# A change to a kernel

A Trainium2 kernel in raw Bass. Each change is traced through the code before it is run; then its result is given, and at the end why.

## The inputs

From the reference program:

~~~python
D_MODEL = 2048
BATCH = 1
SEQ = 256
DEPTH = 2
PLE_DIM = 256
D_A = D_MODEL // 2
A_GROUPS = 8
CONV_A_WIDTH = 31
D_B = D_MODEL // 2
RG_HEADS = 8
RG_HEAD_DIM = D_B // RG_HEADS
CONV_B_WIDTH = 4
RG_C = 8.0
SB_HEADS = 16
SB_HEAD_DIM = D_MODEL // SB_HEADS
BLOCK_Q = 128
D_FF = 4 * D_MODEL
N_EVEN = (DEPTH + 1) // 2
N_ODD = DEPTH // 2
EPS = 1e-6
D_IN_REC = 2 * D_A + 2 * D_B
kernel_name = "hybrid_conformer_rglru_stickbreaking_trunk"
_drawn_inputs = setup_inputs
def setup_inputs(seed: int = 0) -> dict:
    key = jax.random.key(seed)
    ks = jax.random.split(key, 32)
    f32 = jnp.float32
    nrm = lambda k, shape, fan_in: jax.random.normal(k, shape, f32) * (fan_in ** -0.5)
    gain = lambda k, shape: 1.0 + 0.05 * jax.random.normal(k, shape, f32)
    small = lambda k, shape: 0.02 * jax.random.normal(k, shape, f32)
    a_c = jax.random.uniform(ks[16], (N_EVEN, D_B), f32, 0.9, 0.999)
    a0 = a_c ** (1.0 / RG_C)
    rg_lambda = jnp.log(a0) - jnp.log1p(-a0)
    return {
        "x": jax.random.normal(ks[0], (BATCH, SEQ, D_MODEL), f32),
        "p": jax.random.normal(ks[1], (DEPTH, BATCH, SEQ, PLE_DIM), f32),
        "norm_mix_g": gain(ks[2], (DEPTH, D_MODEL)),
        "norm_mlp_g": gain(ks[3], (DEPTH, D_MODEL)),
        "norm_ple_g": gain(ks[4], (DEPTH, D_MODEL)),
        "norm_f_g": gain(ks[5], (D_MODEL,)),
        "w_in_rec": nrm(ks[6], (N_EVEN, D_MODEL, D_IN_REC), D_MODEL),
        "conv_a_w": nrm(ks[7], (N_EVEN, CONV_A_WIDTH, D_A), CONV_A_WIDTH),
        "conv_a_b": small(ks[8], (N_EVEN, D_A)),
        "ln_a_g": gain(ks[9], (N_EVEN, D_A)),
        "ln_a_b": small(ks[10], (N_EVEN, D_A)),
        "conv_b_w": nrm(ks[11], (N_EVEN, CONV_B_WIDTH, D_B), CONV_B_WIDTH),
        "conv_b_b": small(ks[12], (N_EVEN, D_B)),
        "w_rg_a": nrm(ks[13], (N_EVEN, RG_HEADS, RG_HEAD_DIM, RG_HEAD_DIM), RG_HEAD_DIM),
        "b_rg_a": small(ks[14], (N_EVEN, D_B)),
        "w_rg_x": nrm(ks[15], (N_EVEN, RG_HEADS, RG_HEAD_DIM, RG_HEAD_DIM), RG_HEAD_DIM),
        "b_rg_x": small(ks[17], (N_EVEN, D_B)),
        "rg_lambda": rg_lambda,
        "w_out_rec": nrm(ks[18], (N_EVEN, D_A + D_B, D_MODEL), D_A + D_B),
        "w_qkv": nrm(ks[19], (N_ODD, D_MODEL, 3 * D_MODEL), D_MODEL),
        "w_o_attn": nrm(ks[20], (N_ODD, D_MODEL, D_MODEL), D_MODEL),
        "w_mlp_up": nrm(ks[21], (DEPTH, D_MODEL, D_FF), D_MODEL),
        "w_mlp_down": nrm(ks[22], (DEPTH, D_FF, D_MODEL), D_FF),
        "w_ple_proj": nrm(ks[23], (DEPTH, PLE_DIM, D_MODEL), PLE_DIM),
        "w_ple_gate": nrm(ks[24], (DEPTH, D_MODEL, D_MODEL), D_MODEL),
    }
def setup_inputs(seed=0):
    import zlib
    import numpy as np
    out = dict(_drawn_inputs(seed))
    spreads = {}
    factors = {'norm_ple_g': 7.326, 'conv_a_b': 3.157, 'ln_a_b': 6.832, 'b_rg_a': 52.824, 'b_rg_x': 29.04}
    for name, (base, spread) in spreads.items():
        noise = np.random.default_rng([zlib.crc32(name.encode()), seed]).standard_normal(out[name].shape)
        drawn = base * np.exp(spread * noise) if base else spread * noise
        out[name] = __import__('jax').numpy.asarray(drawn.astype(out[name].dtype))
    for name, factor in factors.items():
        out[name] = (out[name] * factor).astype(out[name].dtype)
    return out
~~~

## The kernel

This version passes the check below. Parts that the changes do not touch are left out, as marked.

~~~python
from contextlib import ExitStack
import concourse.bass as bass
from concourse import mybir
P = 128
D = 2048
T = 256
DA = D // 2
DB = D // 2
CA = 31
CB = 4
DH = 128
NT = D // P
NG = D // T
NRAW = 4
NSPL = 8
EPS = 1e-6
PAD_A = CA - 1
PAD_B = CB - 1
XRP = PAD_B + T + 1
ALU = mybir.AluOpType
ACT = mybir.ActivationFunctionType
F32 = mybir.dt.float32
F32R = mybir.dt.float32r
AX_X = mybir.AxisListType.X
G_REC, C_REC = 0, 2
C_RG = 16
G_GLU, C_GLU = 8, 34
G_OUTB, C_OUTB = 16, 66
G_PLE0, C_PLE0 = 24, 82
G_OUTA, C_OUTA = 32, 87
G_MLP0, C_MLP0 = 40, 103
G_GATE0, C_GATE0 = 104, 359
G_QKV, C_QKV = 112, 391
G_PLE1, C_PLE1 = 136, 487
G_OUT1, C_OUT1 = 144, 492
G_MLP1, C_MLP1 = 152, 524
G_GATE1, C_GATE1 = 216, 780
# ... lines 38 to 50 stand in the diff
def pool_adds(pair, k):
    return pair * (TAPS_POOL - 1) + max(k, 1)
LAM_STEPS = 17
OUT_PIECES = ((0, 2), (2, 6), (6, 11), (11, 16))
SUMMED = tuple(k for k in range(C_GLU + 17, C_PLE0, 2) if (k - C_GLU - 17) % 8 < 6)
def cuts(m):
    return m - sum(1 for k in SUMMED if k < m)
def sums(m):
    return sum(1 for k in SUMMED if k < m and k % NSPL == m % NSPL)
GAIN = 0
CONV_A_W = GAIN + 7 * NT
CONV_A_B = CONV_A_W + 8 * CA
LN_G = CONV_A_B + 8
LN_B = LN_G + 8
CONV_B_W = LN_B + 8
CONV_B_B = CONV_B_W + 8 * CB
RG_BA = CONV_B_B + 8
RG_BX = RG_BA + 8
LAMBDA = RG_BX + 8
NPAR = LAMBDA + 8
def trunk(nc, xT, pT, par, w_in, w_rg_a, w_rg_x, w_out, w_qkv, w_o, w_up, w_down, w_proj, w_gate, outT):
    with ExitStack() as ctx:
        def sb(name, shape, dt=F32):
            return ctx.enter_context(nc.sbuf_tensor(name, shape, dt))
        def sem(name):
            return ctx.enter_context(nc.semaphore(name))
        raw = sb("raw", [P, NRAW, 4, 256])
        spl = sb("spl", [P, NSPL, 4, 2, 256], F32R)
        h = sb("h", [P, NT, T])
        cross = sb("cross", [P, 2, T])
        tv = sb("tv", [P, 2, T])
        nacc = sb("nacc", [P, T])
        rB = sb("rB", [P, T])
# ... lines 84 to 94 left out
        XA = sb("XA", [P, NT, 2, T], F32R)
        with nc.sbuf_tensor("glu", [P, 8, PAD_A + T], F32) as glu, \
                nc.sbuf_tensor("xrp", [P, 2, XRP], F32) as xrp, \
                nc.sbuf_tensor("rest", [P, 8 * 2 * T - 8 * (PAD_A + T) - 2 * XRP], F32) as rest, \
                nc.sbuf_tensor("rg", [P, 8, 2, T], F32) as rg:
            prod = rest[:, 0:NPROD * T].rearrange("p (k n) -> p k n", k=NPROD)
        XB = sb("XB", [P, NT, 2, T], F32R)
        with nc.sbuf_tensor("qk0", [P, 2, 2, 2, T], F32R) as qk0, nc.sbuf_tensor("v0", [P, 2, 2, T], F32R) as v0, \
                nc.sbuf_tensor("te", [P, 2, 384], F32) as te:
            pass
        pp = sb("pp", [P, NT, T])
        with nc.sbuf_tensor("wrg", [P, 2, 4, 2, 256], F32R) as wrg:
            pass
        with nc.sbuf_tensor("mlt", [P, 8, T], F32) as mlt, nc.sbuf_tensor("dec", [P, 8, T], F32) as dec:
            pass
        with nc.sbuf_tensor("y", [P, 8, T], F32) as y, nc.sbuf_tensor("y2", [P, T], F32) as y2, \
                nc.sbuf_tensor("dg", [P, NDG, P], F32) as dg, nc.sbuf_tensor("ident", [P, P], F32) as ident:
            pass
        qk1 = sb("qk1", [P, 2, 2, 2, T], F32R)
        v1 = sb("v1", [P, 2, 2, T], F32R)
# ... lines 115 to 118 left out
        Z = ctx.enter_context(nc.psum_tensor("Z", [P, 2, 512], F32))
# ... lines 120 to 130 left out
        first_lo = sem("first_lo")
        half_done = sem("half_done")
        half_cross = sem("half_cross")
        half_step = sem("half_step")
        half_scaled = sem("half_scaled")
        half_sig = sem("half_sig")
        half_h = sem("half_h")
        half_sq = sem("half_sq")
        ident_ready = sem("ident_ready")
        rstd_spread = sem("rstd_spread")
        consts_ready = sem("consts_ready")
        cross_copied = sem("cross_copied")
        sum_ready = sem("sum_ready")
        res_ready = sem("res_ready")
        sq_ready = sem("sq_ready")
        res_hi = sem("res_hi")
        sq_folded = sem("sq_folded")
        res_tiles = sem("res_tiles")
        nacc_clear = sem("nacc_clear")
        stat_ready = sem("stat_ready")
        root_ready = sem("root_ready")
        rstd_ready = sem("rstd_ready")
        up_relu = sem("up_relu")
        up_sq = sem("up_sq")
        up_hi = sem("up_hi")
        up_tiles = sem("up_tiles")
        gate_scaled = sem("gate_scaled")
        gate_sig = sem("gate_sig")
        gate_mul = sem("gate_mul")
# ... lines 160 to 165 stand in the diff
        ln_sum = sem("ln_sum")
        dg_ready = sem("dg_ready")
        dg_used = sem("dg_used")
        conv_taken = sem("conv_taken")
        xr_step = sem("xr_step")
        xr_hi = sem("xr_hi")
        xr_tiles = sem("xr_tiles")
        gr_scaled = sem("gr_scaled")
        gr_ready = sem("gr_ready")
        rg_done = sem("rg_done")
        rg_act = sem("rg_act")
        rg_vec = sem("rg_vec")
        ln_part = sem("ln_part")
        ln_stat = sem("ln_stat")
        ln_act = sem("ln_act")
        ln_vec = sem("ln_vec")
        qk_scaled = sem("qk_scaled")
        qk_hi = sem("qk_hi")
        qk_split = sem("qk_split")
        z_ready = sem("z_ready")
        z_abs = sem("z_abs")
        z_exp = sem("z_exp")
        z_log = sem("z_log")
        soft_raw = sem("soft_raw")
        soft_ready = sem("soft_ready")
        soft_hi = sem("soft_hi")
        soft_split = sem("soft_split")
        logw_ready = sem("logw_ready")
        logw_cut = sem("logw_cut")
# ... lines 195 to 210 left out
        def counts(base, turns):
            return base > 0 or not isinstance(turns, int)
        def crossed(g):
            return g - (32 if g >= G_MLP0 else 0) - (8 if g >= G_OUT1 else 0)
        def lo_there(engine, m, it):
            if m in SUMMED:
                engine.wait_ge(lo_summed[m % NSPL], 16 * sums(m) + 16)
            elif counts(m + 1, it):
# ... lines 219 to 221 left out
        def par_col(c):
            return params[:, bass.ds(c, 1)]
        def gain(n, t):
            return par_col(t + (GAIN + n * NT))
        block = ctx.enter_context(nc.Block())
        @block.sync
        def _(sp):
# ... lines 229 to 231 left out
            def load_group(m, it, w, col, row0=0, rows=(0, 4, 8, 12)):
                for j, r in enumerate(rows):
# ... lines 234 to 295 left out
            for j, w in enumerate((w_rg_a, w_rg_x)):
# ... lines 297 to 325 left out
            for q, (t0, t1) in enumerate(OUT_PIECES):
# ... lines 327 to 331 left out
        def _(pool):
# ... lines 333 to 336 left out
            pool.memset(glu[:, :, 0:PAD_A], 0.0)
# ... lines 338 to 341 left out
            pool.affine_select(out=tl[:, 0, P:2 * P], in_=tl[:, 0, 0:P], compare_op=ALU.is_ge, fill=0.0, base=0,
                               pattern=[[-1, P]], channel_multiplier=1)
            pool.affine_select(out=ident[:, :], in_=y2[:, 0:P], compare_op=ALU.is_equal, fill=0.0, base=0,
                               pattern=[[-1, P]], channel_multiplier=1)
            pool.affine_select(out=mask[:, :], in_=tl[:, 1, 0:P], compare_op=ALU.is_gt, fill=0.0, base=0,
                               pattern=[[1, P]], channel_multiplier=-1).then_inc(consts_ready, 1)
            for n, m in enumerate(SUMMED):
# ... lines 349 to 353 left out
                for k in range(max(1, turn * TAPS_POOL // 3), (turn + 1) * TAPS_POOL // 3):
                    pool.wait_ge(prod_ready, pair * TAPS_POOL + k + 1)
                    o = y[:, 2 * pair, :]
                    if k == 1:
                        pool.tensor_tensor(o, prod[:, prod_slot(pair, 0), :], prod[:, prod_slot(pair, 1), :],
                                           ALU.add).then_inc(pool_step, 1)
                    else:
                        pool.wait_ge(pool_step, pool_adds(pair, k - 1))
                        pool.tensor_tensor(o, o, prod[:, prod_slot(pair, k), :], ALU.add).then_inc(pool_step, 1)
# ... lines 363 to 370 left out
            pool.affine_select(out=tl[:, 1, 0:P], in_=tl[:, 0, 0:P], compare_op=ALU.is_equal, fill=0.0, base=0,
                               pattern=[[-1, P]], channel_multiplier=1).then_inc(ident_ready, 1)
        @block.tensor
        def _(pe):
# ... lines 375 to 415 left out
            def small_gemm(g, m, x, tiles, rows, mid=None):
                pe.wait_ge(sum_ready, g - 1 if g == G_GLU else g - 2 if g - G_GLU < 3 else g - 3)
                for j, row in enumerate(rows):
# ... lines 419 to 429 left out
            def gemm(g, gi, m, it, x, tiles=None, rows=(0, 4, 8, 12), tokens_out=False, mid=None, releases=1, sums=None):
                if sums is not None:
                    pe.wait_ge(sum_ready, sums)
                elif counts(g - 1, gi):
                    pe.wait_ge(sum_ready, gi + (g - 1))
                for j, row in enumerate(rows):
# ... lines 436 to 453 left out
            def stats(n, columns=False):
# ... lines 455 to 457 left out
                mm = pe.matmul(Z[:, 0, 0:256], onesD[:, :], nacc[:, :], start=True, stop=True)
                if columns:
                    for t in range(2):
                        mm = pe.matmul(Z[:, 0, 256 + t:257 + t], nacc[:, t * P:(t + 1) * P], onesD[:, 0:1],
# ... lines 462 to 479 left out
            def scores(pr, i, s):
# ... lines 481 to 484 left out
                for e in range(2):
                    for kt, cols, qs in ((0, slice(0, 256), slice(0, 256)), (1, slice(256, 384), slice(P, 256))):
                        kc = slice(kt * P, (kt + 1) * P)
                        for n, (kh, qh) in enumerate(((0, 0), (0, 1), (1, 0))):
                            mm = pe.matmul(Z[:, e, cols], k[:, e, kh, kc], q[:, e, qh, qs],
                                           start=(n == 0 and kt == 0), stop=False, skip_group_check=True)
                mm.then_inc(z_ready, 1)
            def suffix_sums(pr, i):
                pe.wait_ge(soft_split, i * 2 + (pr + 1))
                for e in range(2):
                    for hl in range(2):
                        pe.matmul(Z[:, e, 0:384], ngtri[:, :], ws[:, e, hl, 0:384],
                                  start=False, stop=False, skip_group_check=True)
                        mm = pe.matmul(Z[:, e, P:256], ngone[:, :], ws[:, e, hl, 256:384],
                                       start=False, stop=(hl == 1), skip_group_check=True)
                mm.then_inc(logw_ready, 1)
            def values(pr, i, s):
# ... lines 502 to 506 left out
                for e in range(2):
                    hc = slice(e * P, (e + 1) * P)
                    for kt, cols, wc in ((0, slice(0, 256), slice(0, 256)), (1, slice(P, 256), slice(256, 384))):
                        for n, (vh, wh) in enumerate(((0, 0), (0, 1), (1, 0))):
# ... lines 511 to 540 left out
            def by_halves(g, m, x):
                b = 2 * (g % 2)
                pe.wait_ge(sum_ready, g - 1)
                for o in range(2):
                    c = slice(o * P, (o + 1) * P)
                    for j in range(4):
# ... lines 547 to 555 left out
                        else:
                            for q in range(4):
                                for n, (wh, xh) in enumerate(((0, 0), (0, 1), (1, 0))):
# ... lines 559 to 562 left out
            def last_stats():
                pe.wait_ge(sq_folded, 111)
                for t in range(2):
                    pe.matmul(Z[:, 0, t:t + 1], nacc[:, t * P:(t + 1) * P], onesD[:, 0:1],
                              start=(t == 0), stop=False, skip_group_check=True)
                pe.wait_ge(half_sq, 2)
                for t in range(2):
                    mm = pe.matmul(Z[:, 0, t:t + 1], tv[:, 1, t * P:(t + 1) * P], onesD[:, 0:1],
# ... lines 571 to 602 left out
            def rg_head(pair, j):
# ... lines 604 to 607 left out
                B, x = (Z, O)[pair % 2][:, j, :], XB[:, 8 + 2 * pair + j, :, :]
                for a in range(2):
                    w = wrg[:, a, pair, :, j * P:(j + 1) * P]
                    for n, (wh, xh) in enumerate(((0, 0), (0, 1), (1, 0))):
                        mm = pe.matmul(B[:, a * T:(a + 1) * T], w[:, wh, :], x[:, xh, :], start=(a == 0 and n == 0),
# ... lines 613 to 619 left out
            rg_head(0, 1)
            gemm(G_REC + 5, 0, C_REC + 20, 0, XA)
            rg_head(1, 0)
            rg_head(1, 1)
            gemm(G_REC + 6, 0, C_REC + 24, 0, XA)
            rg_head(2, 0)
            rg_head(2, 1)
            gemm(G_REC + 7, 0, C_REC + 28, 0, XA)
            rg_head(3, 0)
            rg_head(3, 1)
            def conv(pair, part, parts):
                if part == 0 and pair == 0:
                    pe.wait_ge(rg_act, 7)
                if part == 0:
                    pe.wait_ge(glu_ready, pair + 1)
                if part == 0 and pair >= 2:
                    pe.wait_ge(conv_taken, pair - 1)
                n = TAPS_PE[pair]
                for k in range(part * n // parts, (part + 1) * n // parts):
                    tap = taps_upto(pair) + k
                    pe.wait_ge(dg_ready, tap + 1)
                    pe.matmul(O[:, pair % 2, 0:256], dg[:, tap % NDG, :], glu[:, bass.ds(pair * 2 + 1, 1), k:k + T],
                              start=(k == 0), stop=(k == n - 1), skip_group_check=True).then_inc(dg_used, 1)
            rows = (0, 4, 8, 12)
            small_gemm(G_GLU, C_GLU, XA, None, rows)
            small_gemm(G_GLU + 1, C_GLU + 4, XA, None, rows)
            for c in range(1, 4):
                small_gemm(G_GLU + 2 * c, C_GLU + 8 * c, XA, None, rows, None if c == 1 else lambda: conv(c - 2, 2, 3))
                small_gemm(G_GLU + 2 * c + 1, C_GLU + 8 * c + 4, XA, None, rows, lambda: conv(c - 1, 0, 3))
                conv(c - 1, 1, 3)
# ... lines 650 to 660 stand in the diff
            mlp(G_MLP0, C_MLP0, XA, XB, 8, 1, 0)
            after_norm(G_GATE0, C_GATE0, XA, 16, 2)
            def pair(s, i, first):
                g, m = G_QKV + 3 * s, C_QKV + 12 * s
                if first:
                    first_pair(g, m, XB, after_res(24), lambda: stats(3, columns=True))
                else:
                    gemm(g, i * 6, m, i * 3, XB)
                    gemm(g + 1, i * 6, m + 4, i * 3, XB, mid=lambda: suffix_sums(s - 1, i))
                gemm(g + 2, i * 6, m + 8, i * 3, XB, tokens_out=True,
                     mid=None if first else lambda: values(s - 1, i, (s - 1) % 2))
                scores(s, i, s)
            pair(0, 0, True)
            pair(1, 0, False)
            with pe.Fori(1, 4) as i:
                pair(0, i, False)
                pair(1, i, False)
            ple(G_PLE1, C_PLE1, 1, range(8))
            suffix_sums(7, 0)
            square(G_OUT1, C_OUT1, XA, [(att_tiles, 2 * j + 2) for j in range(4)], lambda: values(7, 0, 1))
            mlp(G_MLP1, C_MLP1, XB, XA, 32, 4, 32)
            after_norm(G_GATE1, C_GATE1, XB, 40, 5, halves=True)
            last_stats()
        @block.scalar
        def _(act):
            def copy(out, in_, scale=1.0):
                return act.activation(out, in_, ACT.Copy, scale=scale)
            def split(m, it=0):
                if m < CHUNKS:
                    act.wait_ge(raw_landed[m % NRAW], it * (16 * 8 // NRAW) + 16 * (m // NRAW + 1))
# ... lines 691 to 719 left out
            def norm(n, columns=False):
                act.wait_ge(stat_ready, n + 1)
                r = act.activation(rB[:, :], Z[:, 0, 0:256], ACT.Sqrt, bias=epsb[:, :])
                if columns:
                    r = act.activation(rC[:, :], Z[:, 0, 256:258], ACT.Sqrt, bias=epsb[:, :])
# ... lines 725 to 727 left out
            def res_his(t0, n, X):
                for j in range(2):
                    r = act.activation(X[:, bass.ds(t0 + j, 1), 0, :], h[:, bass.ds(t0 + j, 1), :], ACT.Identity,
                                       scale=gain(n, t0 + j))
                r.then_inc(res_hi, 1)
            def residual(added, hidx, t0, n, X):
# ... lines 734 to 737 left out
                else:
                    act.wait_ge(sq_ready, hidx - 31)
                    for j in range(2):
                        hj = h[:, bass.ds(t0 + j, 1), :]
                        r = act.activation(hj, hj, ACT.Identity, scale=gain(n, t0 + j))
# ... lines 743 to 802 left out
            def last_gate(g, n):
                act.wait_ge(sum_ready, g)
                for o in range(2):
# ... lines 806 to 810 left out
                    if o == 1:
                        act.activation(lamc[:, 0:1], epsb[:, :], ACT.Sqrt)
                        act.wait_ge(stat_ready, 7)
                        act.activation(rC[:, :], Z[:, 0, 0:2], ACT.Sqrt, bias=epsb[:, :]).then_inc(root_ready, 1)
# ... lines 815 to 818 left out
                    act.activation(h[:, 14 + o, :], h[:, 14 + o, :], ACT.Identity,
                                   scale=gain(n, 14 + o)).then_inc(out_scaled, 1)
            act.dma_start(params[:, 0:CONV_A_W], par[:, 0:CONV_A_W]).then_inc(par_landed, 16)
            act.dma_start(params[:, CONV_A_W:], par[:, CONV_A_W:]).then_inc(par_rest, 16)
            act.wait_ge(consts_ready, 2)
            act.activation(small[:, 3, 0:1], epsb[:, :], ACT.Identity)
# ... lines 825 to 845 left out
            act.activation(small[:, 1, :], small[:, 0, :], ACT.Exp, scale=-1.0).then_inc(lam_exp, 1)
# ... lines 847 to 852 left out
            def head_sigmoids(pair):
                act.wait_ge(rg_done, pair * 2 + 2)
                for j in range(2):
                    for a, bias in enumerate((RG_BA, RG_BX)):
                        r = act.activation(rg[:, 2 * pair + j, a, :], (Z, O)[pair % 2][:, j, a * T:(a + 1) * T],
                                           ACT.Sigmoid, bias=par_col(2 * pair + bias + j))
# ... lines 859 to 899 left out
            def rg_exp(half):
                act.wait_ge(lam_chain, LAM_STEPS)
                act.wait_ge(rg_act, (2, 7)[half])
                for t in range(4 * half, 4 * half + 4):
                    r = act.activation(dec[:, t, :], rg[:, t, 0, :], ACT.Exp, scale=nlamc[:, t:t + 1])
                r.then_inc(rg_act, 1)
            def rg_tanh(half):
                for t in range(4 * half, 4 * half + 4):
                    r = act.activation(mlt[:, t, :], rg[:, t, 0, :], ACT.Tanh, scale=lamc[:, t:t + 1])
# ... lines 909 to 923 left out
            split(18)
            take_cross(G_REC + 2, 0, (chunk_used, 12))
            split(19)
            round_x(0)
            gelu_gate(0)
            for m in range(20, 24):
                split(m)
            round_x(1)
            split(24)
            take_cross(G_REC + 3, 0, (chunk_used, 16))
            split(25)
            gelu_gate(1)
            rec_pair(2)
            rec_pair(3)
            split(C_GLU + NSPL)
            rg_sqrt(1)
            split(C_GLU + NSPL + 1)
            split(C_GLU + NSPL + 2)
            split(C_GLU + NSPL + 3)
            split(C_GLU + NSPL + 4)
            split(C_GLU + NSPL + 5)
            glu_gate(0)
            split(C_GLU + NSPL + 6)
            split(C_GLU + NSPL + 7)
            def tap_matrices(pair, part, parts):
                n = TAPS_PE[pair]
                for k in range(part * n // parts, (part + 1) * n // parts):
                    tap = taps_upto(pair) + k
                    if tap >= NDG:
# ... lines 953 to 958 stand in the diff
                    j, g = FIRSTS + k, pair * TAPS_POOL + k
                    if g >= NPROD:
                        act.wait_ge(pool_step, pool_adds((g - NPROD) // TAPS_POOL, (g - NPROD) % TAPS_POOL))
# ... lines 962 to 967 stand in the diff
                    if 1 <= q < 7:
                        products(c - 1, q - 1)
                    if c == 1 and q == 4:
                        act.wait_ge(rg_vec, 12)
                        copy(XB[:, 8:16, 0, :], pp[:, 0:8, :]).then_inc(rg_act, 1)
                glu_gate(c)
            act.wait_ge(rg_vec, 11)
            glu_pair(1)
            for c in range(2, 4):
                glu_pair(c)
            def ple_out(g, m, layer, units):
                for u in units:
                    if u == 0:
                        act.wait_ge(sum_ready, g)
                    act.wait_ge(*((ple_done, 7 * layer + u + 1) if u < 7 else (chunk_used, m + 5)))
                    copy(pp[:, 2 * u:2 * u + 2, :], ps[:, (g + u) % 4, :]).then_inc(sum_ready, 1)
            def ln_silu(k):
                act.wait_ge(ln_vec, 3 + k)
                for t in range(4 * k, 4 * k + 4):
                    r = act.activation(y[:, t, :], y[:, t, :], ACT.Silu, scale=par_col(LN_G + t), bias=par_col(LN_B + t))
                r.then_inc(ln_act, 1)
# ... lines 989 to 994 stand in the diff
                if s == 7:
                    ln_silu(0)
                for q in range(2):
                    split(C_OUTB + 2 * s + q + NSPL)
                    if 1 <= 2 * s + q < 7:
# ... lines 1000 to 1006 stand in the diff
                    act.wait_ge(ln_stat, 2)
                    act.activation(nacc[:, :], Z[:, 0, 0:256], ACT.Sqrt, bias=epsb[:, :]).then_inc(ln_act, 1)
            ln_silu(1)
            ple_out(G_PLE0, C_PLE0, 0, (0, 1))
            ln_round(1)
            ple_out(G_PLE0, C_PLE0, 0, range(2, 8))
            period(C_PLE0, 0, 5)
            for s in range(NG):
                period(C_OUTA + 2 * s, 0, 2)
                residual((sum_ready, G_OUTA + s + 1), None, 2 * s, 1, XA)
            mlp(G_MLP0, C_MLP0, 0, H_MLP0, 1, XB, 2, XA)
            gates(G_GATE0, C_GATE0, 0, H_GATE0, 2, 3, XB)
            def soft_abs(pr, i):
                act.wait_ge(z_ready, i * 2 + (pr + 1))
                act.activation(te[:, :, :], Z[:, :, 0:384], ACT.Abs).then_inc(z_abs, 1)
            def soft_exp(pr, i):
                act.wait_ge(z_abs, i * 2 + (pr + 1))
                act.activation(te[:, :, :], te[:, :, :], ACT.Exp, scale=-1.0).then_inc(z_exp, 1)
                act.wait_ge(z_exp, i * 2 + (pr + 1))
                act.activation(te[:, :, :], te[:, :, :], ACT.Ln, bias=1.0).then_inc(z_log, 1)
            def soft_round(pr, i):
                act.wait_ge(soft_ready, i * 2 + (pr + 1))
                copy(ws[:, :, 0, :], tl[:, :, :]).then_inc(soft_hi, 1)
            def weights_exp(pr, i):
                act.wait_ge(logw_cut, i * 2 + (pr + 1))
                act.activation(tl[:, :, :], tl[:, :, :], ACT.Exp).then_inc(w_exp, 1)
            def weights_round(pr, i):
                act.wait_ge(w_ready, i * 2 + (pr + 1))
                copy(ws[:, :, 0, :], tl[:, :, :]).then_inc(w_hi, 1)
# ... lines 1036 to 1081 left out
        def _(dve):
# ... lines 1083 to 1110 left out
            def take_sum(g, gi, out=None):
                b = 2 * (g % 2)
                dve.wait_ge(cross_copied, gi + (crossed(g) + 1))
                dve.tensor_tensor(tv[:, :, :] if out is None else out, cross[:, :, :], ps[:, b:b + 2, 0:256],
                                  ALU.add).then_inc(sum_ready, 1)
            def scaled(g, gi, out, done):
                dve.wait_ge(sum_ready, gi + (g + 1))
                dve.tensor_tensor(out, tv[:, :, :], bcast(rB[:, :], 2), ALU.mult).then_inc(done, 1)
# ... lines 1119 to 1130 left out
            def fold(f):
                dve.wait_ge(sq_ready, f + 1)
                dve.tensor_tensor(tv[:, 0, :], tv[:, 0, :], tv[:, 1, :], ALU.add).then_inc(sq_folded, 1)
                dve.wait_ge(sq_folded, f * 2 + 1)
                dve.tensor_tensor(nacc[:, :], nacc[:, :], tv[:, 0, :], ALU.add).then_inc(sq_folded, 1)
                dve.wait_ge(sq_folded, f * 2 + 2)
            def res_los(f, t0, n, X):
                dve.wait_ge(res_hi, f + 1)
                for j in range(2):
                    r = dve.scalar_tensor_tensor(
                        out=X[:, bass.ds(t0 + j, 1), 1, :], in0=h[:, bass.ds(t0 + j, 1), :], scalar=gain(n, t0 + j),
                        in1=X[:, bass.ds(t0 + j, 1), 0, :].bitcast(F32), op0=ALU.mult, op1=ALU.subtract)
                r.then_inc(res_tiles, 1)
            def add_h(hidx, t0):
                ht = h[:, bass.ds(t0, 2), :]
                dve.tensor_tensor(ht, ht, tv[:, :, :], ALU.add).then_inc(res_ready, 1)
# ... lines 1147 to 1151 left out
            def up(g, gi, m, it, u, t0, hid, norm_n=None, first=False):
# ... lines 1153 to 1156 left out
                dve.scalar_tensor_tensor(out=tv[:, :, :], in0=tv[:, :, :], scalar=0.0, in1=bcast(rB[:, :], 2),
                                         op0=ALU.max, op1=ALU.mult).then_inc(up_relu, 1)
# ... lines 1159 to 1165 left out
            def gate(g, gi, m, it, k, f, hidx, t0, n, X, norm_n=None, first=False):
# ... lines 1167 to 1174 left out
                dve.tensor_tensor(tv[:, :, :], tv[:, :, :], pp[:, bass.ds(t0, 2), :], ALU.mult).then_inc(gate_mul, 1)
# ... lines 1176 to 1223 left out
            def last_gate(g, f):
                for o in range(2):
                    v, t, b = tv[:, o, :], 14 + o, 2 * (g % 2) + o
                    if o == 0:
                        dve.wait_ge(half_cross, 1)
                        dve.tensor_tensor(v, cross[:, 0, :], ps[:, b, 0:256], ALU.add).then_inc(half_step, 1)
                        dve.wait_ge(half_step, 1)
                        dve.tensor_tensor(v, v, rB[:, :], ALU.mult).then_inc(half_scaled, 1)
                    else:
                        dve.wait_ge(half_done, 2)
                        dve.tensor_tensor(v, ps[:, b, 0:256], rB[:, :], ALU.mult).then_inc(half_scaled, 1)
                    dve.wait_ge(half_sig, o + 1)
                    dve.tensor_tensor(v, v, pp[:, t, :], ALU.mult).then_inc(half_step, 1)
                    dve.wait_ge(half_step, 2 + o)
                    dve.tensor_tensor(h[:, t, :], h[:, t, :], v, ALU.add).then_inc(half_h, 1)
                    if o == 0:
                        dve.wait_ge(half_sq, 1)
                        dve.tensor_tensor(nacc[:, :], nacc[:, :], v, ALU.add).then_inc(sq_folded, 1)
                    else:
                        dve.wait_ge(half_h, 2)
                        dve.tensor_tensor(v, h[:, t, :], h[:, t, :], ALU.mult).then_inc(half_sq, 1)
# ... lines 1245 to 1268 left out
            def fold_x(k):
# ... lines 1270 to 1272 left out
                dve.tensor_tensor(pp[:, 0:4, :], pp[:, 0:4, :], pp[:, 4 * k:4 * k + 4, :], ALU.add).then_inc(sq_folded, 1)
            xr = xrp[:, :, PAD_B:PAD_B + T]
# ... lines 1275 to 1282 left out
            dve.tensor_tensor(pp[:, 0:2, :], pp[:, 0:2, :], pp[:, 2:4, :], ALU.add).then_inc(sq_folded, 1)
            split(11)
            dve.wait_ge(sq_folded, 4)
            dve.tensor_tensor(nacc[:, :], pp[:, 0, :], pp[:, 1, :], ALU.add).then_inc(sq_folded, 12)
            def short_conv(c):
                for n in range(2 * CB):
# ... lines 1289 to 1291 left out
                    x, w = xrp[:, j, k:k + T].unsqueeze(1), par_col(t * CB + (CONV_B_W + k))
                    o = pp[:, bass.ds(t, 1), :]
                    if k == 0:
                        r = dve.tensor_scalar(o, x, w, par_col(t + CONV_B_B), ALU.mult, ALU.add)
                    else:
                        r = dve.scalar_tensor_tensor(out=o, in0=x, scalar=w, in1=o, op0=ALU.mult, op1=ALU.add)
                    r.then_inc(xr_step, 1)
            def x_value(c):
                take_sum(G_REC, c * 2)
                scaled(G_REC, c * 2, xrp[:, :, PAD_B:PAD_B + T], xr_step)
# ... lines 1302 to 1333 left out
            dve.tensor_tensor(xr, xr, bcast(rB[:, :], 2), ALU.mult).then_inc(xr_step, 1)
            short_conv(0)
            dve.wait_ge(sum_ready, 2)
            dve.tensor_tensor(tv[:, :, :], tv[:, :, :], bcast(rB[:, :], 2), ALU.mult).then_inc(gr_scaled, 1)
# ... lines 1338 to 1344 left out
            dve.tensor_tensor(xr, xr, bcast(rB[:, :], 2), ALU.mult).then_inc(xr_step, 1)
# ... lines 1346 to 1355 left out
            def decay_rates():
                dve.wait_ge(lam_exp, 1)
                link(dve.tensor_scalar(s2, e_, 2.0, None, ALU.add))
                link(dve.reciprocal(s2, s2))
                link(dve.tensor_tensor(s1, e_, s2, ALU.mult))
                link(dve.tensor_tensor(s2, s1, s1, ALU.mult))
                link(dve.tensor_scalar(poly, s2, 1.0 / 17, None, ALU.mult))
                for k in (15, 13, 11, 9, 7, 5, 3):
                    link(dve.scalar_tensor_tensor(out=poly, in0=poly, scalar=1.0 / k, in1=s2, op0=ALU.add, op1=ALU.mult))
                link(dve.scalar_tensor_tensor(out=poly, in0=poly, scalar=1.0, in1=s1, op0=ALU.add, op1=ALU.mult))
                link(dve.tensor_scalar(s2, lam, 0.0, -1.0, ALU.min, ALU.mult))
                link(dve.scalar_tensor_tensor(out=s1, in0=poly, scalar=2.0, in1=s2, op0=ALU.mult, op1=ALU.add))
                link(dve.tensor_scalar(lamc[:, :], s1, 8.0, None, ALU.mult))
                link(dve.tensor_scalar(nlamc[:, :], s1, -8.0, None, ALU.mult))
# ... lines 1370 to 1374 left out
            def rg_input(half):
                dve.wait_ge(rg_act, (2, 7)[half])
                v = i_[:, part(half), :]
                dve.tensor_tensor(v, v, pp[:, part(half), :], ALU.mult).then_inc(rg_vec, 1)
            def rg_decay(half):
                dve.wait_ge(rg_act, (4, 9)[half])
                d = dec[:, part(half), :]
                dve.tensor_tensor(r_[:, part(half), :], d, d, ALU.mult).then_inc(rg_vec, 1)
            def rg_root(half):
                dve.wait_ge(rg_vec, (1, 8)[half])
                v = mlt[:, part(half), :]
                dve.scalar_tensor_tensor(out=v, in0=r_[:, part(half), :], scalar=1.0, in1=v,
                                         op0=ALU.add, op1=ALU.mult).then_inc(rg_vec, 1)
            def rg_drive(half):
# ... lines 1389 to 1391 left out
                dve.tensor_tensor(v, v, mlt[:, part(half), :], ALU.mult).then_inc(rg_vec, 1)
            def rg_scan(half):
                dve.wait_ge(rg_vec, (4, 10)[half])
                for t in range(4 * half, 4 * half + 4):
                    r = dve.tensor_tensor_scan(rg[:, t, 0, :], dec[:, t, :], rg[:, t, 1, :], 0.0, ALU.mult, ALU.add)
                r.then_inc(rg_vec, 1)
            def rg_out(half):
                dve.wait_ge(rg_vec, (5, 11)[half])
                dve.tensor_tensor(pp[:, part(half), :], r_[:, part(half), :],
                                  pp[:, 4 * half + 8:4 * half + 12, :], ALU.mult).then_inc(rg_vec, 1)
# ... lines 1402 to 1407 left out
            def take_scaled(g, m, out):
                dve.wait_ge(chunk_used, m + 4)
                dve.tensor_tensor(out, ps[:, g % 4, :].rearrange("p (o n) -> p o n", o=2), bcast(rB[:, :], 2),
                                  ALU.mult).then_inc(sum_ready, 1)
                dve.wait_ge(sum_ready, g + 1)
            def glu_value(c):
                take_scaled(G_GLU + 2 * c, C_GLU + 8 * c, glu[:, 2 * c:2 * c + 2, PAD_A:])
            def glu_gate(c, meanwhile=None):
# ... lines 1416 to 1419 left out
                gl = glu[:, bass.ds(c * 2, 2), PAD_A:]
                dve.tensor_tensor(gl, gl, tv[:, :, :], ALU.mult).then_inc(glu_ready, 1)
                dve.wait_ge(glu_ready, c + 1)
            dve.wait_ge(gr_ready, 4)
            rg_input(1)
            split(C_REC + NSPL + 30)
            rg_out(0)
            glu_value(0)
            rg_decay(1)
            rg_root(1)
            split(C_REC + NSPL + 31)
            split(C_GLU + NSPL)
            rg_drive(1)
            rg_scan(1)
            split(C_GLU + NSPL + 1)
            split(C_GLU + NSPL + 2)
            rg_out(1)
            split(C_GLU + NSPL + 3)
            split(C_GLU + NSPL + 4)
            glu_gate(0, lambda: split(C_GLU + NSPL + 5))
            split(C_GLU + NSPL + 6)
            split(C_GLU + NSPL + 7)
            def conv(pair, q):
                a = pair % 2 * T
                first, second = Z[:, 0, a:a + T], Z[:, 1, a:a + T]
                base, on_pe = steps_upto(pair), TAPS_PE[pair]
                def seconds(n):
                    return n * (CA - on_pe) // FIRSTS
                if q == 0:
# ... lines 1449 to 1484 stand in the diff
                        continue
                    a = y[:, 0, :] if t == 1 else nacc[:, :]
                    if t > 1:
                        dve.wait_ge(ln_sum, t - 1)
                    r = dve.tensor_tensor(nacc[:, :], a, y[:, t, :], ALU.add)
                    r.then_inc(*((ln_sum, 1) if t < 7 else (ln_part, 1)))
            def glu_pair(c):
                for q in range(8):
                    conv(c - 1, q)
                    split(C_GLU + NSPL + 8 * c + q)
                    if q == 3:
                        glu_value(c)
                        if c >= 2:
                            conv_end(c - 2)
                glu_gate(c)
            for c in range(1, 4):
                glu_pair(c)
            def add_small(g, m, t0):
                dve.wait_ge(chunk_used, m + 2)
                ht = h[:, bass.ds(t0, 2), :]
                dve.tensor_tensor(ht, ht, ps[:, g % 4, :].rearrange("p (o n) -> p o n", o=2), ALU.add).then_inc(sum_ready, 1)
            def tree(out):
                dve.tensor_tensor(dec[:, 0:4, :], dec[:, 0:4, :], dec[:, 4:8, :], ALU.add).then_inc(ln_sum, 1)
                dve.wait_ge(ln_sum, 7)
                dve.tensor_tensor(dec[:, 0:2, :], dec[:, 0:2, :], dec[:, 2:4, :], ALU.add).then_inc(ln_sum, 1)
                dve.wait_ge(ln_sum, 8)
                dve.tensor_tensor(out, dec[:, 0, :], dec[:, 1, :], ALU.add).then_inc(ln_part, 1)
            for s in range(NG):
# ... lines 1513 to 1519 stand in the diff
                        for k in range(2):
# ... lines 1521 to 1527 stand in the diff
                        tree(nacc[:, :])
                add_small(G_OUTB + s, C_OUTB + 2 * s, 2 * s)
                if s == 1:
                    conv_end(2)
                if s == 3:
                    conv_end(3)
            for k in range(2):
                dve.wait_ge(ln_act, 4 + 2 * k)
                lo_of(XB, 4 * k, 4, y[:, 4 * k:4 * k + 4, :]).then_inc(ya_tiles, 1)
            period(C_PLE0, 0, 5)
            dve.wait_ge(ln_vec, 4)
            clear(1)
            for s in range(NG):
                add_small(G_OUTA + s, C_OUTA + 2 * s, 2 * s)
                dve.wait_ge(sum_ready, G_OUTA + s + 1)
                split(C_OUTA + 2 * s + NSPL)
                split(C_OUTA + 2 * s + 1 + NSPL)
                residual(8 + s, 2 * s, 1, XA)
            mlp(G_MLP0, C_MLP0, 0, H_MLP0, 1, XB, 16, 2, XA)
            gates(G_GATE0, C_GATE0, 0, 24, H_GATE0, 2, 3, XB)
            z = Z[:, :, 0:384]
            def keep_earlier_keys(done):
                d = tl[:, :, :].rearrange("p e (b n) -> p e b n", n=P)[:, :, 0:3:2, :]
                dve.tensor_tensor(d, d, mask[:, :].unsqueeze(1).unsqueeze(1).broadcast_to([P, 2, 2, P]),
                                  ALU.mult).then_inc(done, 1)
            def soft_sum(pr, i):
                dve.wait_ge(z_log, i * 2 + (pr + 1))
                dve.scalar_tensor_tensor(out=tl[:, :, :], in0=z, scalar=0.0, in1=te[:, :, :],
                                         op0=ALU.max, op1=ALU.add).then_inc(soft_raw, 1)
# ... lines 1557 to 1575 left out
            def qkv(part, s, i, first=False):
# ... lines 1577 to 1592 left out
                if part == 0:
                    dve.scalar_tensor_tensor(out=tv[:, :, :], in0=tv[:, :, :], scalar=float(DH) ** -0.5,
                                             in1=bcast(rB[:, :], 2), op0=ALU.mult, op1=ALU.mult).then_inc(qk_scaled, 1)
                elif part == 1:
                    dve.tensor_tensor(tv[:, :, :], tv[:, :, :], bcast(rB[:, :], 2), ALU.mult).then_inc(qk_scaled, 1)
                else:
                    for t in range(2):
                        r = dve.tensor_scalar(tv[:, t, :], tv[:, t, :], rC[:, t:t + 1], None, ALU.mult)
# ... lines 1601 to 1627 left out
            for q, (t0, t1) in enumerate(OUT_PIECES):
                dve.wait_ge(out_scaled, (1, 3, 6, 9)[q])
                hq = h[:, t0:t1, :]
                dve.tensor_tensor(hq, hq, bcast(O[:, 0, 0:256], t1 - t0), ALU.mult).then_inc(out_ready, 1)
# ... lines 1632 to 1634 left out
def kernel(x, p, norm_mix_g, norm_mlp_g, norm_ple_g, norm_f_g, w_in_rec, conv_a_w, conv_a_b, ln_a_g, ln_a_b,
# ... lines 1636 to 1641 left out
    taps_a = np.asarray(conv_a_w)[0].reshape(CA, 8, P).transpose(2, 1, 0).reshape(P, 8 * CA)
# ... lines 1643 to 1645 left out
    ins = {
        "xT": np.asarray(x)[0].T, "pT": np.asarray(p)[:, 0].transpose(0, 2, 1), "par": par,
# ... lines 1648 to 1654 left out
    out = nc.dram_tensor("outT", (D, T), F32, kind="ExternalOutput").ap()
    trunk(nc, outT=out, **aps)
    r = run_bass_kernel_spmd(nc, [{f"in_{k}": v for k, v in ins.items()}], core_ids=[0])
    return np.ascontiguousarray(r.results[0]["outT"].T)[None]
~~~

## The check

Each version is built for the chip and then run in the instruction-level simulator with its race detector on. The run must end, and the outputs must be finite and agree with the reference within bounds. A version can fail by a data race, a semaphore race, a deadlock, NaN or inf, wrong values, a read of memory that it has not written, or a refusal by the build. The simulator fills memory that was never written with NaN and refuses most reads of bytes that still belong to an earlier tile. The race detector takes semaphore waits and drains, with what follows from them, as order. Queue order serves between TensorE's matmuls and transposes, except in the row-tile case below; on another engine it does not order a compute instruction's write after an earlier compute instruction's read, whatever the distance. It also counts as data races, when nothing orders them, two engines on one PSUM bank and 32-partition quadrant, reads included; two matmuls from different row tiles of one tiling mode into one bank and quadrant; and two Pool instructions in which different Q7 cores both read or both write the same 16 partitions, the cores being counted from each operand's start partition. A wait on an engine's compute instruction covers its earlier compute instructions. Most reads of SBUF or PSUM bytes last written under another tensor's name are refused, padding included.

## Change 1, to the kernel above

~~~diff
--- before.py
+++ after.py
@@ -38,13 +38,13 @@
 CHUNKS = 812
 H_MLP0, H_GATE0, H_OUT1, H_MLP1, H_GATE1 = 0, 32, 40, 48, 80
 NDG = 22
-TAPS_PE = (13, 12, 12, 12)
+TAPS_PE = (11, 11, 11, 12)
 TAPS_POOL = 12
 FIRSTS = CA - TAPS_POOL
 def taps_upto(pair):
     return sum(TAPS_PE[:pair])
 def steps_upto(pair):
-    return sum(FIRSTS + CA - n for n in TAPS_PE[:pair])
+    return sum(FIRSTS + CA - n - 2 for n in TAPS_PE[:pair])
 NPROD = 5
 def prod_slot(pair, k):
     return (pair * TAPS_POOL + k) % NPROD
@@ -160,6 +160,7 @@
         glu_sig = sem("glu_sig")
         glu_ready = sem("glu_ready")
         conv_step = sem("conv_step")
+        first_taps_ready = sem("first_taps_ready")
         pool_step = sem("pool_step")
         prod_ready = sem("prod_ready")
         conv_mixed = sem("conv_mixed")
@@ -650,11 +651,13 @@
             def ln_mean(n):
                 pe.wait_ge(ln_part, n)
                 pe.matmul(Z[:, 0, 0:256], onesA[:, :], nacc[:, :], start=True, stop=True).then_inc(ln_stat, 1)
-            mids = {0: lambda: conv(2, 2, 3), 4: lambda: ln_mean(1), 6: lambda: ln_mean(2)}
+            mids = {0: lambda: conv(2, 2, 3), 6: lambda: ln_mean(2)}
             for s in range(NG):
+                if s == 5:
+                    ln_mean(1)
                 small_gemm(G_OUTB + s, C_OUTB + 2 * s, XB, [(yb_tiles, 1), (yb_tiles, 2)], (8, 12), mids.get(s))
-                if s < 4:
-                    conv(3, s, 4)
+                if 1 <= s < 4:
+                    conv(3, s - 1, 3)
             ple(G_PLE0, C_PLE0, 0, range(8))
             for s in range(NG):
                 small_gemm(G_OUTA + s, C_OUTA + 2 * s, XB, [(ya_tiles, 1), (ya_tiles, 2)], (0, 4))
@@ -953,6 +956,15 @@
                         act.wait_ge(dg_used, tap + 1 - NDG)
                     act.activation(dg[:, tap % NDG, :], ident[:, :], ACT.Copy,
                                    scale=par_col((pair * 2 + 1) * CA + (CONV_A_W + k))).then_inc(dg_ready, 1)
+            def first_taps(pair):
+                act.wait_ge(glu_ready, pair + 1)
+                if pair >= 2:
+                    act.wait_ge(conv_taken, pair - 1)
+                a = pair % 2 * T
+                for j, k in enumerate((0, TAPS_PE[pair])):
+                    act.activation(Z[:, j, a:a + T], glu[:, 2 * pair + j, k:k + T], ACT.Identity,
+                                   bias=par_col(pair * 2 + j + CONV_A_B),
+                                   scale=par_col((pair * 2 + j) * CA + (CONV_A_W + k))).then_inc(first_taps_ready, 1)
             def products(pair, turn):
                 act.wait_ge(glu_ready, pair + 1)
                 for k in range(turn * TAPS_POOL // 6, (turn + 1) * TAPS_POOL // 6):
@@ -962,6 +974,7 @@
                     copy(prod[:, prod_slot(pair, k), :], glu[:, 2 * pair, j:j + T],
                          par_col(2 * pair * CA + (CONV_A_W + j))).then_inc(prod_ready, 1)
             def glu_pair(c):
+                first_taps(c - 1)
                 for q in range(8):
                     tap_matrices(c - 1, q, 8)
                     split(C_GLU + NSPL + 8 * c + q)
@@ -989,6 +1002,7 @@
             def ln_round(k):
                 act.wait_ge(ln_act, 3 + 2 * k)
                 copy(XB[:, 4 * k:4 * k + 4, 0, :], y[:, 4 * k:4 * k + 4, :]).then_inc(ln_act, 1)
+            first_taps(3)
             for s in range(NG):
                 if s < 4:
                     tap_matrices(3, s, 4)
@@ -1000,7 +1014,7 @@
                         products(3, 2 * s + q - 1)
                     if s == 7 and q == 0:
                         ln_round(0)
-                    if s == 4 and q == 0:
+                    if s == 4 and q == 1:
                         act.wait_ge(ln_vec, 1)
                         act.activation(dec[:, :, :], y[:, :, :], ACT.Square).then_inc(ln_act, 1)
                 if s == 5:
@@ -1449,36 +1463,38 @@
                     dve.wait_ge(glu_ready, pair + 1)
                 for n in range(q * FIRSTS // 8, (q + 1) * FIRSTS // 8):
                     x, w = glu[:, 2 * pair, n:n + T], par_col(pair * (2 * CA) + (CONV_A_W + n))
-                    if n == 0:
-                        r = dve.tensor_scalar(first, x, w, par_col(pair * 2 + CONV_A_B), ALU.mult, ALU.add)
-                    else:
-                        dve.wait_ge(conv_step, base + n + seconds(n - 1))
-                        r = dve.scalar_tensor_tensor(out=first, in0=x, scalar=w, in1=first, op0=ALU.mult, op1=ALU.add)
-                    r.then_inc(conv_step, 1)
+                    if n == 1:
+                        dve.wait_ge(first_taps_ready, 2 * pair + 1)
+                    elif n > 1:
+                        dve.wait_ge(conv_step, base + n - 1 + max(0, seconds(n - 1) - 1))
+                    if n > 0:
+                        dve.scalar_tensor_tensor(out=first, in0=x, scalar=w, in1=first, op0=ALU.mult,
+                                                 op1=ALU.add).then_inc(conv_step, 1)
                     if seconds(n + 1) > seconds(n):
                         j = seconds(n)
                         x = glu[:, 2 * pair + 1, on_pe + j:on_pe + j + T]
                         w = par_col(pair * (2 * CA) + (CONV_A_W + CA + on_pe + j))
-                        if j == 0:
-                            r = dve.tensor_scalar(second, x, w, par_col(pair * 2 + (1 + CONV_A_B)), ALU.mult, ALU.add)
-                        else:
+                        if j == 1:
+                            dve.wait_ge(first_taps_ready, 2 * pair + 2)
+                        elif j > 1:
                             n0 = max(k for k in range(n) if seconds(k + 1) > seconds(k))
-                            dve.wait_ge(conv_step, base + n0 + 1 + j)
-                            r = dve.scalar_tensor_tensor(out=second, in0=x, scalar=w, in1=second,
+                            dve.wait_ge(conv_step, base + n0 + j - 1)
+                        if j > 0:
+                            o = y[:, 2 * pair + 1, :] if j == CA - on_pe - 1 else second
+                            r = dve.scalar_tensor_tensor(out=o, in0=x, scalar=w, in1=second,
                                                          op0=ALU.mult, op1=ALU.add)
-                        r.then_inc(conv_step, 1)
+                            r.then_inc(conv_step, 1)
                 if q == 7:
                     dve.wait_ge(conv_step, steps_upto(pair + 1))
             def conv_end(pair):
                 dve.wait_ge(dg_used, taps_upto(pair + 1))
                 a = pair % 2 * T
-                dve.tensor_copy(y[:, 2 * pair + 1, :], Z[:, 1, a:a + T]).then_inc(conv_mixed, 1)
                 dve.wait_ge(pool_step, pool_adds(pair, TAPS_POOL - 1))
                 first = y[:, 2 * pair, :]
                 dve.tensor_tensor(first, first, Z[:, 0, a:a + T], ALU.add).then_inc(conv_mixed, 1)
-                dve.wait_ge(conv_mixed, 2 * pair + 2)
                 second = y[:, 2 * pair + 1, :]
                 dve.tensor_tensor(second, second, O[:, pair % 2, 0:256], ALU.add).then_inc(conv_taken, 1)
+                dve.wait_ge(conv_mixed, pair + 1)
                 dve.wait_ge(conv_taken, pair + 1)
                 for t in (2 * pair, 2 * pair + 1):
                     if t == 0:
@@ -1513,7 +1529,7 @@
                 for q in range(2):
                     if s < 4:
                         conv(3, 2 * s + q)
-                    if s == 6 and q == 0:
+                    if s == 6 and q == 1:
                         dve.wait_ge(ln_act, 2)
                         dve.reciprocal(nacc[:, :], nacc[:, :]).then_inc(ln_vec, 1)
                         dve.wait_ge(ln_vec, 2)
@@ -1521,7 +1537,7 @@
                             yk = y[:, 4 * k:4 * k + 4, :]
                             dve.tensor_tensor(yk, yk, bcast(nacc[:, :], 4), ALU.mult).then_inc(ln_vec, 1)
                     split(C_OUTB + 2 * s + q + NSPL)
-                    if s == 4 and q == 0:
+                    if s == 4 and q == 1:
                         dve.wait_ge(ln_stat, 1)
                         dve.tensor_tensor(y[:, :, :], y[:, :, :], bcast(Z[:, 0, 0:256], 8), ALU.subtract).then_inc(ln_vec, 1)
                         dve.wait_ge(ln_act, 1)
~~~

### Trace

1. Hunks in diff order.
 - Constants: `TAPS_PE` goes from (13,12,12,12) to (11,11,11,12), and `steps_upto` subtracts 2 per pair.
 - A new semaphore `first_taps_ready`.
 - PE: `ln_mean(1)` moves to the head of s == 5, and conv(3) now runs in three parts at s = 1, 2, 3.
 - ACT: the new `first_taps(pair)` writes `Z[:, 0, a:a+T]` and `Z[:, 1, a:a+T]`. It is called at each `glu_pair` head and once as `first_taps(3)`.
 - ACT: the Square of y moves from q == 0 to q == 1 at s = 4.
 - DVE: `conv` drops the n == 0 and j == 0 instructions, takes its waits from `first_taps_ready`, and writes the last second tap into y. `conv_end` drops the tensor_copy and changes its `conv_mixed` waits.
 - DVE: the reciprocal at s = 6 and the mean subtraction at s = 4 move to q == 1.

2. Constants. `FIRSTS = CA - TAPS_POOL` = 31 - 12 = 19. `steps_upto(1)` = 19 + 31 - 11 - 2 = 37. Likewise `steps_upto(2)` = 74 and `steps_upto(3)` = 111. Pair 3 adds 19 + 31 - 12 - 2 = 36, giving 147. PE's tap offsets are 0, 11, 22, 33, with a total of 45. Both PE and ACT use the same `taps_upto`, so the dg ring of 22 stays consistent.

3. `first_taps(0)`, legality. ACT reads glu in SBUF and writes fp32 to PSUM with per-partition scale and bias, which ScalarE may do. Z is [P, 2, 512] fp32, so j = 0 is one bank and j = 1 is the next. Columns `k:k+T` with k = 0 and k = 11 lie inside 286. The coefficients match the removed DVE lines: column 0 for tile 0, and column CA + 11 for tile 1.

4. Question: can `first_taps(0)` hit the last rg use of Z? ACT waits `glu_ready` 1, which DVE raises in `glu_gate(0)`. Before that, DVE passes `rg_input(1)`, which waits `rg_act` 7. That count comes from ACT after the head sigmoids that read Z and O. The earlier reads are therefore ordered through DVE's wait and the `glu_ready` increment.

5. Question: can ACT and DVE meet in one bank? In conv(0, 0), n runs over range(0, 2). At n = 1, DVE waits `first_taps_ready` ≥ 1 and touches only `Z[:, 0]`, while ACT may still be writing `Z[:, 1]`, the other bank. The second row's j = 1 waits for 2. For pair 1, ACT waits `glu_ready` 2, which follows DVE's wait on all of conv(0). Pair 2 also waits `conv_taken` 1. The banks are kept apart.

6. DVE interior waits for pair 0, on_pe = 11, base = 0. `seconds(n)` = n * 20 // 19.
 - n = 0: seconds(1) = 1 > 0, so j = 0, and nothing is issued.
 - n = 1: first row issued, count 1. seconds(2) = 40 // 19 = 2, so j = 1 is issued, count 2.
 - n = 2: the wait is 0 + 2 - 1 + max(0, 1 - 1) = 1, which names the n = 1 add. It is issued, count 3. For j = 2, n0 = 1 and the wait is 0 + 1 + 2 - 1 = 2, which names j = 1. Count 4.
 - n = 9: the wait is 8 + max(0, 8 - 1) = 15. Counts before it are 8 firsts and 8 seconds, 16 in all, and the n = 8 add is number 15. This is right.
 The dependences inside the body hold.

7. Last trip, n = 18. seconds(18) = 360 // 19 = 18 and seconds(19) = 380 // 19 = 20. The value jumps by two in one trip. The code is `if seconds(n + 1) > seconds(n):` with `j = seconds(n)`, so only j = 18 is issued. No trip has seconds(n) = 19, so j = 19 is never issued.

8. What that removes. The j = 19 instruction is the one whose `j == CA - on_pe - 1` (31 - 11 - 1 = 19) selects `y[:, 2 * pair + 1, :]` as output. Tap 30 of the second tile is lost, and the y tile is never written by conv.

9. Increments of `conv_step` for pair 0. The first row gives n = 1..18, which is 18. The second row gives j = 1..18, also 18. The total is 36. At q == 7, DVE executes `dve.wait_ge(conv_step, steps_upto(pair + 1))`, which is 37.

10. Could another engine supply the 37th? The printed ACT code raises `first_taps_ready`, and Pool raises `pool_step`. In the earlier version pair 0 counted 19 firsts plus 18 seconds = 37 = `steps_upto(1)`, all from DVE, so nothing else fed the semaphore. Later increments would come from DVE itself, behind this wait. DVE blocks in conv(0, 7), before `split(C_GLU + NSPL + 15)` and `glu_gate(1)`. `glu_ready` then never reaches 2, ACT stops in its own `glu_gate(1)`, and PE starves for chunks.

11. Old values and pair 3. With 13 on PE, 18n // 19 rises by at most one; with 12, 19n // 19 = n. Those cover every j. Pair 3 still uses 12, and gives 18 firsts plus j = 1..18 = 36, matching its share. Only 11 breaks the pacing formula.

12. Remaining hunks. `conv_end` would read the unwritten y tile for pairs 0 to 2, but conv_end(0) comes in glu_pair(2), behind the stuck wait. `conv_mixed` rises once per pair, matching `pair + 1`. PE's conv(3) parts s - 1 of 3 cover all 12 taps. `ln_mean(1)` at s == 5 sits before its gemm; DVE's wait on it at s = 4, q == 1 is also never reached.

13. Weighing. No race is visible ahead of DVE's first full conv pass. The missing increment is fixed arithmetic and holds on every schedule. The unwritten y read and the lost tap would come later and are masked. The forecast is that DVE will wait for `conv_step` 37 with only 36 ever given, and the run will deadlock.

Verdict before the run: it deadlocks (chance of passing: 2 in 100).

### Result

The version deadlocked.

~~~text
DeadlockException: Deadlock detected!
simulate(): machine quiescent with 9 timeline(s) still parked — deadlock:
  Core 0: DVE waits for an instruction of its own.
  The program has branches, so an instruction said to be still to come may never run.
  Core 0: DVE is stuck at I-12646 (EventSemaphore, just before kernel.py:1101): conv_step (Sem155) is 36 and must be >= 37. DVE I-12656 (TensorScalarPtr, kernel.py:1471) would add 1, but comes 6 instructions after this wait, on the same engine; 107 more instructions would add to it.
  Core 0: PE is stuck at I-2921 (EventSemaphore, just before kernel.py:642): glu_ready (Sem154) is 1 and must be >= 2. DVE I-12652 (TensorTensor, kernel.py:1435) would add 1, but comes 4 instructions after I-12646, where DVE is stuck; 2 more instructions would add to it.
  Core 0: SP is stuck at I-218 (DMACopy, kernel.py:232): lo_ready (Sem105) is 54 and must be >= 55. DVE I-12647 (TensorTensor, kernel.py:1101) would add 1, but comes 1 instruction after I-12646, where DVE is stuck; 265 more instructions would add to it.
  Core 0: PL is stuck at I-1602 (EventSemaphore, just before kernel.py:352): hi_ready (Sem104) is 58 and must be >= 60. ACT I-9457 (Activation, kernel.py:690) would add 1, but comes 5 instructions after I-9450, where ACT is stuck; 273 more instructions would add to it.
  Core
~~~

## Trying a fix

Steps 7 and 9 found this: DVE's own conv_step stands at 36 while its wait needs 37, the j = 19 tap being missing. A repair must issue each j up to seconds(n + 1), and let a second tap of one trip wait for the first.

~~~diff
--- before.py
+++ after.py
@@ -1471,6 +1471,5 @@
                         dve.scalar_tensor_tensor(out=first, in0=x, scalar=w, in1=first, op0=ALU.mult,
                                                  op1=ALU.add).then_inc(conv_step, 1)
-                    if seconds(n + 1) > seconds(n):
-                        j = seconds(n)
+                    for j in range(seconds(n), seconds(n + 1)):
                         x = glu[:, 2 * pair + 1, on_pe + j:on_pe + j + T]
                         w = par_col(pair * (2 * CA) + (CONV_A_W + CA + on_pe + j))
@@ -1478,5 +1477,5 @@
                             dve.wait_ge(first_taps_ready, 2 * pair + 2)
                         elif j > 1:
-                            n0 = max(k for k in range(n) if seconds(k + 1) > seconds(k))
+                            n0 = max(k for k in range(n + 1) if seconds(k) < j)
                             dve.wait_ge(conv_step, base + n0 + j - 1)
                         if j > 0:
~~~

At n = 18 both j = 18 and j = 19 are issued. Their waits are base + 34 and base + 36, each naming the preceding second tap, and the pair gives 37 increments. With 12 taps on PE the waits are unchanged. The last tap now fills y before conv_end adds O. The remaining risk is the earlier write of y, the Z handovers or the moved layer-norm steps, which the deadlock hid; the printed waits appear to order them. Chance of passing: 85 in 100.

The patched version passed the check.

The pass confirms that with j = 19 issued the count is met and no hidden fault in the `y` write, the Z handovers or the moved layer-norm steps stops the check; it was not run on a chip. The patch cures the fault and gives up nothing of the change. The added wait orders only a true dependence. The loop serves every pair, so no other place needs mending. Its two edits were not tested apart.

## Why change 1 failed

The rule is arithmetic from the code: the increments issued must reach the count waited for. `steps_upto` counts every tap that neither PE nor Pool takes, less the first one of each tile, which ACT now issues, so the loop must issue every `j` above 0 that `seconds` passes over. The old 13 and 12 taps on PE protected the `if`, as they never make `seconds` jump by two. A chip would hang too: the Trainium skill's page on debugging hangs lists unsatisfiable semaphore waits as a cause.

The trace in hindsight. The forecast was right, and steps 7 and 9 decided it. One clause of step 10 is false: "PE starves for chunks"; PE is parked on `glu_ready` at 1 needing 2. Step 10's claim that ACT stops in its own `glu_gate(1)` is likely but unconfirmed, because the printed message does not give ACT's wait. Step 4 rests on left-out lines for which instruction raises `rg_act` to 7. Step 12's second fault, the `y` tile that conv leaves unwritten, is absent from the patched version, where j = `CA - on_pe - 1` is issued; its effect was not run. The pass settles, for the checker only, the bank doubts of steps 4 and 5.

To carry over. When a tap count feeds an integer pacing formula such as `n * (CA - on_pe) // FIRSTS`, check whether one trip can jump by more than one, and count the issued increments against the total waited for. Check too that the wait chosen for a second item in one trip names the item just before it.
